# A change to a kernel

A Trainium2 kernel in raw Bass. Each change is traced through the code before it is run; then its result is given, and at the end why.

## The inputs

From the reference program:

~~~python
D_MODEL = 2048
BATCH = 1
SEQ = 512
DEPTH = 1
D_MIX = D_MODEL
W_POOL = D_MIX // 4
W_CONV = D_MIX // 4
W_DSA = D_MIX // 4
W_NSA = D_MIX - W_POOL - W_CONV - W_DSA
HEAD_DIM = 128
POOL_WINDOWS = (2, 4, 8, 16)
N_POOL_GROUPS = len(POOL_WINDOWS)
POOL_GROUP = W_POOL // N_POOL_GROUPS
CONV_WIDTH = 31
DSA_HEADS = W_DSA // HEAD_DIM
IDX_HEADS = 8
IDX_DIM = 64
DSA_TOPK_MAX = 256
NSA_HEADS = W_NSA // HEAD_DIM
NSA_CMP_BLOCK = 32
NSA_CMP_STRIDE = 16
NSA_SEL_BLOCK = 64
NSA_SEL_TOPK = 16
NSA_WINDOW = 512
Q_BLOCK = 128
D_FF = ((8 * D_MODEL + 3 * 256 - 1) // (3 * 256)) * 256
DN_ALPHA = (2 * DEPTH) ** 0.25
DN_BETA = (8 * DEPTH) ** -0.25
ATTN_SCALE = HEAD_DIM ** -0.5
IDX_SCALE = (IDX_HEADS * IDX_DIM) ** -0.5
IN_SIZES = (
    W_POOL,
    W_CONV, W_CONV,
    W_DSA, HEAD_DIM, HEAD_DIM,
    IDX_HEADS * IDX_DIM, IDX_DIM, IDX_HEADS,
    W_NSA,
    HEAD_DIM, HEAD_DIM,
    HEAD_DIM, HEAD_DIM,
    HEAD_DIM, HEAD_DIM,
    NSA_HEADS * 3,
)
def setup_inputs(seed: int = 0) -> dict:
    key = jax.random.key(seed)
    ks = jax.random.split(key, 24)
    L = DEPTH
    def nrm(k, shape, scale):
        return jax.random.normal(k, shape, jnp.float32) * scale
    return {
        'x': nrm(ks[0], (BATCH, SEQ, D_MODEL), 1.0),
        'w_in': nrm(ks[1], (L, D_MODEL, D_IN), D_MODEL ** -0.5),
        'w_out': nrm(ks[2], (L, D_MIX, D_MODEL), D_MIX ** -0.5 * DN_BETA),
        'pool_w': nrm(ks[3], (L, N_POOL_GROUPS, POOL_GROUP, POOL_GROUP), POOL_GROUP ** -0.5),
        'pool_scale': 1.0 + nrm(ks[4], (L, W_POOL), 0.1),
        'conv_w': nrm(ks[5], (L, CONV_WIDTH, W_CONV), CONV_WIDTH ** -0.5),
        'conv_b': nrm(ks[6], (L, W_CONV), 0.02),
        'conv_ln_g': 1.0 + nrm(ks[7], (L, W_CONV), 0.05),
        'conv_ln_b': nrm(ks[8], (L, W_CONV), 0.02),
        'conv_pw_w': nrm(ks[9], (L, W_CONV, W_CONV), W_CONV ** -0.5),
        'conv_pw_b': nrm(ks[10], (L, W_CONV), 0.02),
        'cmp_pos_k': nrm(ks[11], (L, NSA_CMP_BLOCK, HEAD_DIM), 0.1),
        'cmp_pos_v': nrm(ks[12], (L, NSA_CMP_BLOCK, HEAD_DIM), 0.1),
        'cmp_k_w1': nrm(ks[13], (L, NSA_CMP_BLOCK * HEAD_DIM, HEAD_DIM), (NSA_CMP_BLOCK * HEAD_DIM) ** -0.5),
        'cmp_k_w2': nrm(ks[14], (L, HEAD_DIM, HEAD_DIM), HEAD_DIM ** -0.5),
        'cmp_v_w1': nrm(ks[15], (L, NSA_CMP_BLOCK * HEAD_DIM, HEAD_DIM), (NSA_CMP_BLOCK * HEAD_DIM) ** -0.5),
        'cmp_v_w2': nrm(ks[16], (L, HEAD_DIM, HEAD_DIM), HEAD_DIM ** -0.5),
        'ln1_g': 1.0 + nrm(ks[17], (L, D_MODEL), 0.05),
        'ln1_b': nrm(ks[18], (L, D_MODEL), 0.02),
        'ln2_g': 1.0 + nrm(ks[19], (L, D_MODEL), 0.05),
        'ln2_b': nrm(ks[20], (L, D_MODEL), 0.02),
        'w_gate_up': nrm(ks[21], (L, D_MODEL, 2 * D_FF), D_MODEL ** -0.5),
        'w_down': nrm(ks[22], (L, D_FF, D_MODEL), D_FF ** -0.5 * DN_BETA),
    }
def setup_inputs(seed=0):
    import zlib
    import numpy as np
    out = dict(_drawn_inputs(seed))
    spreads = {}
    factors = {'conv_b': 8.0,
     'conv_ln_g': 6.256,
     'conv_ln_b': 24.303,
     'conv_pw_b': 8.0,
     'cmp_pos_k': 8.0,
     'cmp_pos_v': 7.445,
     'cmp_k_w1': 4.116,
     'cmp_k_w2': 4.119,
     'ln1_b': 2.731,
     'ln2_b': 2.875,
     'pool_scale': 3.813}
    for name, (base, spread) in spreads.items():
        noise = np.random.default_rng([zlib.crc32(name.encode()), seed]).standard_normal(out[name].shape)
        drawn = base * np.exp(spread * noise) if base else spread * noise
        out[name] = jnp.asarray(drawn.astype(out[name].dtype))
    for name, factor in factors.items():
        out[name] = (out[name] * factor).astype(out[name].dtype)
    return out
~~~

## The kernel

This version passes the check below. Parts that the changes do not touch are left out, as marked.

~~~python
from contextlib import ExitStack
import numpy as np
import concourse.bass as bass
from concourse import mybir
F32 = mybir.dt.float32
F32R = mybir.dt.float32r
ALU = mybir.AluOpType
ACT = mybir.ActivationFunctionType
AX = mybir.AxisListType
P = 128
SEQ = 512
D_MODEL = 2048
KT = D_MODEL // P
TT = SEQ // P
D_FF = 5632
HEADS = 4
IDX_HEADS, IDX_DIM = 8, 64
TOPK = min(256, SEQ // 4)
CONV_WIDTH = 31
CMP_BLOCK, CMP_STRIDE = 32, 16
N_CMP = (SEQ - CMP_BLOCK) // CMP_STRIDE + 1
ALPHA = 2.0 ** 0.25
LN_EPS = 1e-5
ATTN_SCALE = float(P) ** -0.5
IDX_SCALE = float(IDX_HEADS * IDX_DIM) ** -0.5
SLOPES_DSA = [2.0 ** -(2 * h + 1) for h in range(HEADS)]
SLOPES_NSA = [2.0 ** -(2 * h + 2) for h in range(HEADS)]
MASKED = -1e30
PICKED = -3e38
SLAB = 2048
C_POOL, C_A, C_G, C_DQ, C_IQ, C_IK, C_NQ, C_NG = 0, 512, 1024, 1536, 2304, 2816, 2888, 4168
W_IKW, W_NG = IDX_DIM + IDX_HEADS, 3 * HEADS
N_IDX, N_IKWG, N_CONV, N_POOL, N_QKV = 0, 4, 5, 13, 17
N_IN = 33
N_OUT = 16
FF_CHUNKS = D_FF // P
FF_GROUPS = FF_CHUNKS // 4
S_IQ, S_IKWG, S_CONV, S_SPARE, S_POOL, S_DQ, S_DK, S_DV, S_NQ = 0, 4, 5, 9, 10, 14, 18, 19, 20
S_CK, S_CV, S_SK, S_SV, S_WK, S_WV = 24, 25, 26, 27, 28, 29
N_SLOTS = 30
CONV_OUT = [S_SPARE, S_CONV, S_CONV + 1, S_CONV + 2]
VEC_ROWS = CONV_WIDTH + 5
V_CB, V_LG, V_LB, V_PB, V_PS = range(CONV_WIDTH, VEC_ROWS)
UNITS = [(S_DQ + h, S_DK, S_DV, SLOPES_DSA[h]) for h in range(HEADS)]
for _h in range(HEADS):
    UNITS += [(S_NQ + _h, S_SK, S_SV, SLOPES_NSA[_h]), (S_NQ + _h, S_WK, S_WV, SLOPES_NSA[_h])]
N_UNITS = len(UNITS)
N_TILES = N_UNITS * TT
SLAB_OF = {S_POOL + g: N_POOL + g for g in range(4)}
SLAB_OF.update({S_DQ + s: N_QKV + s for s in range(16)})
T_SLOTS = [S_IQ, S_IQ + 1, S_IQ + 2, S_IQ + 3, S_IKWG, S_CONV + 3]
RING = len(T_SLOTS)
TURN_LAG = RING - 1
WEIGH_LAG = TURN_LAG + 2
OUT_LAG = WEIGH_LAG + 1
LO_LAG = OUT_LAG + 1
PW_BANKS = [2, 3, 6, 7]
X1_BANKS = [0, 1, 2, 3, 6, 7]
SEL_OFF = [None, 0, 2 * P, 5 * P]
MIX_ORDER = list(range(4, 8)) + list(range(0, 4)) + list(range(8, 16))
def head_of(u):
    return u if u < HEADS else HEADS + (u - HEADS) // 2
def closes_head(u):
    return u < HEADS or (u - HEADS) % 2 == 1
def build(nc, x, w_in, w_out, pool_w, pool_scale, conv_w, conv_b, conv_ln_g, conv_ln_b, conv_pw_w,
          conv_pw_b, cmp_pos_k, cmp_pos_v, cmp_k_w1, cmp_k_w2, cmp_v_w1, cmp_v_w2, ln1_g, ln1_b,
          ln2_g, ln2_b, w_gate_up, w_down, out):
    with ExitStack() as ctx:
        def sb(name, shape, dt=F32, where=ctx):
            return where.enter_context(nc.sbuf_tensor(name, shape, dt))
        def sem(name):
            return ctx.enter_context(nc.semaphore(name))
        psum = ctx.enter_context(nc.psum_tensor("psum", [P, 8, SEQ], F32))
        act_hi = sb("act_hi", [P, KT, SEQ], F32R)
        act_lo = sb("act_lo", [P, KT, SEQ], F32R)
        w_hi = sb("w_hi", [P, 2, SLAB], F32R)
        w_lo = sb("w_lo", [P, 2, SLAB], F32R)
        raw = sb("raw", [P, 2, SLAB])
        stats = sb("stats", [P, TT, 4, 6])
        moments = sb("moments", [P, TT, 2])
        rstd = sb("rstd", [P, TT])
# ... lines 82 to 87 left out
            def sbm(name, shape):
                return sb(name, shape, F32, mixing)
# ... lines 90 to 113 left out
        acc = sb("acc", [P, TT, D_MODEL], F32, feed)
        ln_g = sb("ln_g", [P, D_MODEL], F32, feed)
        ln_b = sb("ln_b", [P, D_MODEL], F32, feed)
        h_hi = sb("h_hi", [P, 4, SEQ], F32R, feed)
        h_lo = sb("h_lo", [P, 4, SEQ], F32R, feed)
# ... lines 119 to 128 left out
        rstd_conv = proj[:, S_CONV + 3, :]
        tmp_a, tmp_b = blk[:, 0, 0:SEQ], blk[:, 0, SEQ:2 * SEQ]
        cmp_pT = blk[0:N_CMP, :, :].rearrange("c a b -> c (a b)").rearrange("c (h s) -> c h s", h=HEADS)
        late_hi = [act_hi[:, 4 * c:4 * c + 4, :].rearrange("p k n -> p (k n)") for c in range(2)]
        late_lo = [act_lo[:, 4 * c:4 * c + 4, :].rearrange("p k n -> p (k n)") for c in range(2)]
        raw_loaded = [sem(f"raw_loaded{i}") for i in range(2)]
        aux_used = sem("aux_used")
        split_begun = sem("split_begun")
        hi_done = sem("hi_done")
        split_done = sem("split_done")
        slab_done = sem("slab_done")
# ... lines 140 to 197 left out
        tile_done = sem("tile_done")
        tile_added = sem("tile_added")
        var_ready = sem("var_ready")
        std_done = sem("std_done")
        rstd_ready = sem("rstd_ready")
        xn_ready = sem("xn_ready")
        gained = sem("gained")
        x1_ready = [sem(f"x1_ready{i}") for i in range(TT)]
# ... lines 206 to 213 left out
        y_ready = [sem(f"y_ready{i}") for i in range(TT)]
# ... lines 215 to 221 left out
        N_AUX = 6
        FF0 = N_IN + N_OUT
        TILES0 = 8
        def copied(eng, n):
            eng.wait_ge(bank_free[n % 2], n // 2 + 1)
        def tile_ready(eng, group, slab, i):
            if i < TT - 1:
                eng.wait_ge(tile_done, group * (TT - 1) + (i + 1))
            else:
                eng.wait_ge(slab_done, slab + 1)
        def aux_slot(a):
            return (N_IN + a) % 2
        block = ctx.enter_context(nc.Block())
        @block.sync
        def _(sp):
            def load(slot, src, shape_k):
                dst = raw[:, slot, 0:shape_k * (SLAB // shape_k)].rearrange("p (k n) -> p k n", k=shape_k)
                nc.sync.dma_start(dst, src).then_inc(raw_loaded[slot], 16)
            def x_tile(i):
                nc.sync.dma_start(x_nat[:, i, :], x_dram[:, i, :]).then_inc(x_loaded[i], 16)
# ... lines 242 to 267 left out
            def pairs(count, first, column):
                with sp.Fori(0, count) as c:
                    sp.wait_ge(split_done, 2 * c + (first - 1))
                    load(1, win[:, :, bass.ds(c * (2 * P) + column, P)], KT)
                    sp.wait_ge(split_done, 2 * c + first)
                    load(0, win[:, :, bass.ds(c * (2 * P) + (column + P), P)], KT)
# ... lines 274 to 300 left out
            with sp.Fori(1, 4) as n:
                for kq in range(4):
                    sp.wait_ge(split_done, 4 * n + (N_IN + kq - 1))
                    load((kq + 1) % 2, wout[:, 4 * kq:4 * kq + 4, bass.ds(n * SEQ, SEQ)], 4)
            def gate_up(first, chunk):
                for u in range(2):
                    sp.wait_ge(split_done, first + (u - 1))
                    load((u + 1) % 2, wgu[:, :, bass.ds(chunk * P + u * D_FF, P)], KT)
            def down(first, group):
                for n in range(4):
                    sp.wait_ge(split_done, first + (n - 1))
                    load((n + 1) % 2, wdown[:, bass.ds(group * 4, 4), n * SEQ:(n + 1) * SEQ], 4)
            gate_up(FF0, 0)
            gate_up(FF0 + 2, 1)
            for i in range(TT):
                sp.wait_ge(x1_ready[i], 1)
            nc.sync.dma_start(ln_g[:, :], ln2_g.to_broadcast([P, D_MODEL])).then_inc(ln_loaded, 16)
            nc.sync.dma_start(ln_b[:, :], ln2_b.to_broadcast([P, D_MODEL])).then_inc(ln_loaded, 16)
            with sp.Fori(0, FF_GROUPS - 1) as g:
                gate_up(g * 12 + (FF0 + 4), g * 4 + 2)
# ... lines 321 to 331 left out
            for h in range(2):
                sp.wait_ge(y_ready[TT - 1], h + 1)
                cols = slice(h * D_MODEL // 2, (h + 1) * D_MODEL // 2)
                nc.sync.dma_start(out_dram[:, TT - 1, cols], acc[:, TT - 1, cols]).then_inc(stored, 16)
            sp.wait_ge(stored, 16 * (TT + 1))
        @block.gpsimd
        def _(pool):
            nc.gpsimd.memset(ident[:, :], 0.0).then_inc(const_ready, 1)
            pool.wait_ge(const_ready, 1)
            nc.gpsimd.affine_select(out=ident[:, :], in_=ident[:, :], compare_op=ALU.not_equal, fill=1.0,
                                    base=0, pattern=[[-1, P]], channel_multiplier=1).then_inc(ident_ready, 1)
            def split(slot, loads, n, words=SLAB):
                pool.wait_ge(raw_loaded[slot], loads)
                if not (isinstance(n, int) and n < 2):
                    pool.wait_ge(slab_done, n - 1)
                nc.gpsimd.sem_inc(split_begun, 1)
                nc.gpsimd.tensor_scalar(w_hi[:, slot, 0:words], raw[:, slot, 0:words], 1.0, 1.0,
                                        ALU.mult, ALU.mult).then_inc(hi_done, 1)
                pool.wait_ge(hi_done, n + 1)
                nc.gpsimd.tensor_tensor(w_lo[:, slot, 0:words], raw[:, slot, 0:words],
                                        w_hi[:, slot, 0:words].bitcast(F32), ALU.subtract).then_inc(split_done, 1)
            split(0, 16, 0)
            nc.gpsimd.iota(dist[:, :], pattern=[[1, SEQ]], base=-(SEQ - P), channel_multiplier=-1,
                           allow_small_or_imprecise_dtypes=True).then_inc(const_ready, 1)
            pool.wait_ge(const_ready, 2)
            nc.gpsimd.affine_select(out=dist[:, :], in_=dist[:, :], compare_op=ALU.is_ge, fill=MASKED,
                                    base=SEQ - P, pattern=[[-1, SEQ]], channel_multiplier=1).then_inc(const_ready, 1)
            nc.gpsimd.iota(cmp_dist[:, :], pattern=[[-P, TT], [CMP_STRIDE, N_CMP]], base=CMP_BLOCK - 1,
                           channel_multiplier=-1, allow_small_or_imprecise_dtypes=True).then_inc(const_ready, 1)
            pool.wait_ge(const_ready, 4)
            nc.gpsimd.affine_select(out=cmp_dist[:, :], in_=cmp_dist[:, :], compare_op=ALU.is_ge, fill=MASKED,
                                    base=-(CMP_BLOCK - 1), pattern=[[P, TT], [-CMP_STRIDE, N_CMP]],
# ... lines 364 to 381 left out
            def normalise(g):
                u, i = g // TT, g % TT
                p = proj[:, T_SLOTS[g % RING], 0:(i + 1) * P]
                inv = row_inv[:, g % RING:g % RING + 1]
                pool.wait_ge(inv_ready, g + 1)
                if u < HEADS:
                    ins = nc.gpsimd.tensor_scalar(p, p, inv, 1.0, ALU.mult, ALU.mult)
                else:
                    col = W_IKW + 3 * ((u - HEADS) // 2) + 1 + (u - HEADS) % 2
                    ins = nc.gpsimd.tensor_scalar(p, p, inv, iwg[:, i, col:col + 1], ALU.mult, ALU.mult)
                ins.then_inc(prob_ready, 1)
            def split_piece(m, c):
# ... lines 394 to 403 left out
                if c == 3:
                    pool.wait_ge(piece_lo, n_piece)
                    nc.gpsimd.sem_inc(hi_done, 1)
                    nc.gpsimd.sem_inc(split_done, 1)
            pool.wait_ge(gates_ready, 1)
            for g in range(N_TILES):
                normalise(g)
                if g >= TT and g % TT == 0 and g <= 8 * TT:
                    split_piece((g // TT - 1) // 4, (g // TT - 1) % 4)
            def split_pairs(first, end):
                with pool.Fori(first, end) as c:
                    split(1, c * 16 + (odd + 16), 2 * c + N_IN)
                    split(0, c * 16 + (even + 16), 2 * c + (N_IN + 1))
            def add_bias(i, half, done):
                pool.wait_ge(gained, TT * half + i + 1)
                nc.gpsimd.tensor_tensor(acc[:, i, :], acc[:, i, :], ln_b[:, :], ALU.add).then_inc(done[i], 1)
            ff_pair = N_OUT // 2
            split_pairs(1, ff_pair)
            split(1, odd + 16 * (ff_pair + 1), FF0)
            add_bias(0, 0, x1_ready)
            split(0, even + 16 * (ff_pair + 1), FF0 + 1)
            add_bias(2, 0, x1_ready)
            pairs = (N_OUT + 12 * FF_GROUPS) // 2
            split_pairs(ff_pair + 1, pairs - 1)
            n_late = N_IN + 2 * (pairs - 1)
            pool.wait_ge(slab_done, n_late - 2)
            for c, loads in ((0, odd + 16 * pairs), (1, even + 16 * pairs)):
                pool.wait_ge(raw_loaded[1 - c], loads)
                nc.gpsimd.tensor_scalar(late_hi[c], raw[:, 1 - c, :], 1.0, 1.0, ALU.mult, ALU.mult).then_inc(hi_done, 1)
                pool.wait_ge(hi_done, n_late + c + 1)
                nc.gpsimd.tensor_tensor(late_lo[c], raw[:, 1 - c, :], late_hi[c].bitcast(F32),
                                        ALU.subtract).then_inc(split_done, 1)
            for i in range(TT - 1):
                add_bias(i, 1, y_ready)
        @block.tensor
        def _(pe):
            def passes(out_ap, stat_hi, stat_lo, mov_hi, mov_lo, first, last):
                nc.tensor.matmul(out_ap, stat_hi, mov_hi, start=first, stop=False)
                nc.tensor.matmul(out_ap, stat_hi, mov_lo, start=False, stop=False)
                return nc.tensor.matmul(out_ap, stat_lo, mov_hi, start=False, stop=last)
            pe.wait_ge(ident_ready, 1)
            def turn_x(i):
                pe.wait_ge(x_loaded[i], 16)
                for q in range(4):
                    g = 4 * i + q
                    if g >= 6:
                        pe.wait_ge(xt_lo, g - 5)
                    for k in range(4):
                        mm = nc.tensor.transpose(psum[:, 2 + g % 6, k * P:(k + 1) * P],
                                                 x_nat[:, i, (4 * q + k) * P:(4 * q + k + 1) * P], ident[:, :])
                    mm.then_inc(xt_done, 1)
            def feature_slab(bank, slot, ready, m=P):
                pe.wait_ge(split_done, ready)
                for k in range(KT):
                    cols = slice(k * m, (k + 1) * m)
                    mm = passes(psum[0:m, bank, :], w_hi[:, slot, cols], w_lo[:, slot, cols],
                                act_hi[:, k, :], act_lo[:, k, :], k == 0, k == KT - 1)
                return mm
            def proj_slab(n, m=P, free=None):
                parity = n % 2 if isinstance(n, int) else None
                if free is not None:
                    pe.wait_ge(bank_free[parity], free)
                feature_slab(parity, parity, n + 1, m).then_inc(slab_done, 1)
            def proj_pairs(first, count):
                with pe.Fori(0, count) as c:
                    for b in (1, 0):
                        pe.wait_ge(bank_free[b], c + ((first - 1) // 2 + (1 - b)))
                        feature_slab(b, b, 2 * c + (first + 2 - b)).then_inc(slab_done, 1)
# ... lines 472 to 528 left out
            def aux_wait(a):
                slot = aux_slot(a)
                pe.wait_ge(raw_loaded[slot], 16 * (N_IN // 2 + (2 if slot == 0 else 0) + a // 2 + 1))
                return slot
# ... lines 533 to 570 left out
            def scores(g):
                q, k, _, _ = UNITS[g // TT]
                i = g % TT
                if g < 2:
                    pe.wait_ge(mix_split, 4)
                else:
                    pe.wait_ge(scored, g - 1)
                nc.tensor.matmul(psum[:, 2 + g % 2, 0:(i + 1) * P], proj[:, q, i * P:(i + 1) * P],
                                 proj[:, k, 0:(i + 1) * P], start=True, stop=True).then_inc(qk_done, 1)
            def turn(g):
                i = g % TT
                pe.wait_ge(prob_ready, g + 1)
                if g < 2:
                    pe.wait_ge(mix_split, 8)
                else:
                    pe.wait_ge(pt_ready, g - 1)
                for j in range(i + 1):
                    mm = nc.tensor.transpose(psum[:, 4 + g % 2, j * P:(j + 1) * P],
                                             proj[:, T_SLOTS[g % RING], j * P:(j + 1) * P], ident[:, :])
                mm.then_inc(tr_done, 1)
# ... lines 591 to 623 left out
                        mm.then_inc(cmp_t, 1)
            pe.wait_ge(mix_split, 16)
            nc.tensor.sem_inc(tile_added, TILES0)
            def token_slabs(bank0, slots, first, hi, lo, tiles, added):
                for s, slot in enumerate(slots):
                    pe.wait_ge(split_done, first + (s + 1))
                    for i in range(TT):
                        if s == 0:
                            pe.wait_ge(tile_added, added + (i + 1))
                        for k in range(4):
                            t = tiles * s + k
                            toks, cols = slice(i * P, (i + 1) * P), slice(k * SEQ, (k + 1) * SEQ)
                            out_ap = psum[:, bank0 + i, :]
                            first_mm = s == 0 and k == 0
                            last_mm = s == len(slots) - 1 and k == 3
                            nc.tensor.matmul(out_ap, hi[:, t, toks], w_hi[:, slot, cols], start=first_mm, stop=False)
                            nc.tensor.matmul(out_ap, lo[:, t, toks], w_hi[:, slot, cols], start=False, stop=False)
                            mm = nc.tensor.matmul(out_ap, hi[:, t, toks], w_lo[:, slot, cols],
                                                  start=False, stop=last_mm)
                        if i == TT - 1:
                            mm.then_inc(slab_done, 1)
                        elif s == len(slots) - 1:
                            mm.then_inc(tile_done, 1)
            with pe.Fori(0, 2) as c:
                for half in range(2):
                    token_slabs(4 * half, (1, 0, 1, 0), 8 * c + (N_IN + 4 * half), act_hi, act_lo, 4,
                                8 * c + 4 * half)
            def turn_x1(i):
                pe.wait_ge(x1_ready[i], 1)
                for q in range(4):
                    e = 4 * i + q
                    if e >= 6:
                        pe.wait_ge(x1_lo, e - 5)
                    for k in range(4):
                        mm = nc.tensor.transpose(psum[:, X1_BANKS[e % 6], k * P:(k + 1) * P],
                                                 acc[:, i, (4 * q + k) * P:(4 * q + k + 1) * P], ident[:, :])
                    mm.then_inc(x1_t, 1)
            def hidden(j, first, free=None):
                if free is not None:
                    pe.wait_ge(hid_ready, free)
                for u in range(2):
                    feature_slab(4 + 2 * (j % 2) + u, (u + 1) % 2, first + (u + 1)).then_inc(slab_done, 1)
            def down(first, group):
                pe.wait_ge(hid_lo, group * 4 + 4)
                for n in range(4):
                    token_slabs(0, ((n + 1) % 2,), first + n, h_hi, h_lo, 0,
                                group * 16 + (4 * n + TILES0 + 4 * 4 - 4))
            for half in range(2):
                turn_x1(2 * half)
                turn_x1(2 * half + 1)
                pe.wait_ge(x1_lo, 8 * half + 8)
                toks = slice(half * half_toks, (half + 1) * half_toks)
                for u in range(2):
                    pe.wait_ge(split_done, FF0 + 1 + u)
                    for k in range(KT):
                        cols = slice(k * P, (k + 1) * P)
                        mm = passes(psum[:, 4 + u, toks], w_hi[:, (u + 1) % 2, cols], w_lo[:, (u + 1) % 2, cols],
                                    act_hi[:, k, toks], act_lo[:, k, toks], k == 0, k == KT - 1)
                    if half == 1:
                        mm.then_inc(slab_done, 1)
            hidden(1, FF0 + 2)
            with pe.Fori(0, FF_GROUPS - 1) as g:
# ... lines 686 to 695 left out
            def token_tile(bank, i, w_h, w_l, ks):
                toks = slice(i * P, (i + 1) * P)
                for k in ks:
                    cols = slice(k * SEQ, (k + 1) * SEQ)
                    out_ap = psum[:, bank, :]
                    nc.tensor.matmul(out_ap, h_hi[:, k, toks], w_h[:, cols], start=k == 0, stop=False)
                    nc.tensor.matmul(out_ap, h_lo[:, k, toks], w_h[:, cols], start=False, stop=False)
                    mm = nc.tensor.matmul(out_ap, h_hi[:, k, toks], w_l[:, cols], start=False, stop=k == 3)
                return mm
# ... lines 705 to 723 left out
        def _(act):
# ... lines 725 to 730 left out
            def copy_out(n, slot, scale=1.0, rows=P):
                act.wait_ge(slab_done, n + 1)
                nc.scalar.activation(proj[0:rows, slot, :], psum[0:rows, n % 2, :], ACT.Copy,
                                     scale=scale).then_inc(bank_free[n % 2], 1)
            def conv_gate(c):
                n = N_CONV + 2 * c
                act.wait_ge(slab_done, n + 1)
                nc.scalar.activation(proj[:, S_CONV + c, :], psum[:, n % 2, :], ACT.Sigmoid)\
                    .then_inc(bank_free[n % 2], 1)
# ... lines 740 to 801 left out
            def exponentials(g):
                u, w = g // TT, (g % TT + 1) * P
                act.wait_ge(max_ready, g + 1)
                nc.scalar.activation(proj[:, T_SLOTS[g % RING], 0:w], proj[:, T_SLOTS[g % RING], 0:w], ACT.Exp,
                                     bias=neg_max[:, g % RING:g % RING + 1], scale=UNITS[u][3],
                                     accum_out=row_sum[:, g % RING:g % RING + 1]).then_inc(exp_done, 1)
            def turned(g):
                u, i = g // TT, g % TT
                act.wait_ge(tr_done, g + 1)
                if i == 0 and u >= 2:
                    act.wait_ge(pv_done, u - 1)
                dst = pt[:, u % 2, :].rearrange("p (b s) -> p b s", s=P)[:, i:i + 3 * i + 1:3, :]
                nc.scalar.copy(dst, psum[:, 4 + g % 2, 0:(i + 1) * P].rearrange("p (b s) -> p b s", s=P))\
                    .then_inc(pt_ready, 1)
            def head_out(u):
                if closes_head(u):
                    o = head_of(u)
                    act.wait_ge(pv_done, u + 1)
                    nc.scalar.copy(act_hi[:, MIX_ORDER[8 + o], :], psum[:, 6 + o % 2, :]).then_inc(mix_hi, 1)
            for g in range(N_TILES + OUT_LAG):
# ... lines 822 to 825 left out
                if g >= OUT_LAG and (g - OUT_LAG) % TT == TT - 1:
                    head_out((g - OUT_LAG) // TT)
            def deviation(i, half):
                act.wait_ge(var_ready, TT * half + i + 1)
                nc.scalar.activation(std[:, i:i + 1], moments[:, i, 1:2], ACT.Sqrt, bias=eps[:, :])\
                    .then_inc(std_done, 1)
            def normal(i, half):
                act.wait_ge(rstd_ready, TT * half + i + 1)
                nc.scalar.activation(acc[:, i, :], acc[:, i, :], ACT.Identity, bias=shift[:, i:i + 1],
                                     scale=rstd[:, i:i + 1]).then_inc(xn_ready, 1)
            deviation(0, 0)
            for i in range(1, TT):
                deviation(i, 0)
                normal(i - 1, 0)
            normal(TT - 1, 0)
            for i in range(TT):
                for q in range(4):
                    e = 4 * i + q
                    act.wait_ge(x1_t, e + 1)
                    nc.scalar.copy(act_hi[:, 4 * q:4 * q + 4, i * P:(i + 1) * P],
                                   psum[:, X1_BANKS[e % 6], :].rearrange("p (k s) -> p k s", k=4)).then_inc(x1_hi, 1)
            for i in range(TT):
                nc.scalar.mul(acc[:, i, :], acc[:, i, :], ALPHA).then_inc(scaled, 1)
            def gate(j, q, slab):
                act.wait_ge(slab_done, slab + 1)
                if not isinstance(q, int) or q >= 2:
                    act.wait_ge(hid_ready, q - 1)
                nc.scalar.activation(silu_g[:, j % 2, :], psum[:, 4 + 2 * (j % 2), :], ACT.Silu).then_inc(silu_done, 1)
            def hidden_hi(j, q):
                act.wait_ge(hid_ready, q + 1)
                nc.scalar.copy(h_hi[:, j % 4, :], hid[:, j % 2, :]).then_inc(hid_hi, 1)
            gate(0, 0, FF0)
            hidden_hi(0, 0)
# ... lines 859 to 878 left out
        def _(ve):
            chain = [0]
            def link(ins):
                chain[0] += 1
                ins.then_inc(dve, 1)
                ve.wait_ge(dve, chain[0])
# ... lines 885 to 898 left out
            def conv_value(c):
                n = N_CONV + 2 * c + 1
                copied(ve, n - 1)
                ve.wait_ge(slab_done, n + 1)
                nc.vector.tensor_tensor(proj[:, S_CONV + c, :], psum[:, n % 2, :], proj[:, S_CONV + c, :],
                                        ALU.mult).then_inc(bank_free[n % 2], 1)
# ... lines 905 to 998 left out
            def mix_lo(m, bank, **affine):
                lo, hi = act_lo[:, MIX_ORDER[m], :], act_hi[:, MIX_ORDER[m], :].bitcast(F32)
                ve.wait_ge(mix_hi, m + 1)
                if affine:
                    ins = nc.vector.scalar_tensor_tensor(out=lo, in0=psum[:, bank, :], in1=hi, op1=ALU.subtract,
                                                         **affine)
                else:
                    ins = nc.vector.tensor_tensor(lo, psum[:, bank, :], hi, ALU.subtract)
                ins.then_inc(mix_split, 1)
# ... lines 1008 to 1039 left out
            def inverse(g):
                inv = row_inv[:, g % RING:g % RING + 1]
                ve.wait_ge(exp_done, g + 1)
                link(nc.vector.tensor_scalar(inv, row_sum[:, g % RING:g % RING + 1], 1e-30, None, ALU.max))
                nc.vector.reciprocal(inv, inv).then_inc(inv_ready, 1)
            def compressed_probs():
                ve.wait_ge(cmp_exp, HEADS)
                link(nc.vector.tensor_reduce(cmp_r[:, :], rows, AX.X, ALU.add))
                link(nc.vector.tensor_scalar(cmp_r[:, :], cmp_r[:, :], 1e-30, None, ALU.max))
                link(nc.vector.reciprocal(cmp_r[:, :], cmp_r[:, :]))
                gates = iwg[:, :, W_IKW:].rearrange("p i (h b) -> p h i b", b=3)[:, :, :, 0]
                r = cmp_r[:, :].rearrange("p (h i) -> p h i", h=HEADS)
                link(nc.vector.tensor_tensor(r, r, gates, ALU.mult))
                nc.vector.tensor_tensor(rows, rows, cmp_r[:, :].unsqueeze(2).to_broadcast([P, 16, N_CMP]),
                                        ALU.mult).then_inc(cmp_prob, 1)
# ... lines 1055 to 1070 left out
            def add_out(n, i):
                cols = acc[:, i, n * SEQ:(n + 1) * SEQ]
                tile_ready(ve, n, N_IN + 4 * n + 3, i)
                nc.vector.scalar_tensor_tensor(out=cols, in0=cols, scalar=ALPHA, in1=psum[:, 4 * (n % 2) + i, :],
                                               op0=ALU.mult, op1=ALU.add).then_inc(tile_added, 1)
                ve.wait_ge(tile_added, TILES0 + 4 * n + i + 1)
                link(nc.vector.bn_stats(stats[:, i, n, :], cols))
            def add_down(group, slab, n, i, with_stats=False):
                cols = acc[:, i, n * SEQ:(n + 1) * SEQ]
                tile_ready(ve, group * 4 + (4 + n), slab + n, i)
                nc.vector.tensor_tensor(cols, cols, psum[:, i, :], ALU.add).then_inc(tile_added, 1)
                if with_stats:
                    ve.wait_ge(tile_added, group * 16 + (TILES0 + 16 + 4 * n + i + 1))
                    link(nc.vector.bn_stats(stats[:, i, n, :], cols))
            def moments_of(i):
                nc.vector.bn_aggr(moments[:, i, :], stats[:, i, :, :].rearrange("p n s -> p (n s)"))\
                    .then_inc(var_ready, 1)
            def rstd_of(i, half):
                ve.wait_ge(std_done, TT * half + i + 1)
                link(nc.vector.reciprocal(rstd[:, i:i + 1], std[:, i:i + 1]))
                nc.vector.scalar_tensor_tensor(out=shift[:, i:i + 1], in0=moments[:, i, 0:1], scalar=-1.0,
                                               in1=rstd[:, i:i + 1], op0=ALU.mult, op1=ALU.mult)\
                    .then_inc(rstd_ready, 1)
            def gain(i, half):
                ve.wait_ge(xn_ready, TT * half + i + 1)
                nc.vector.tensor_tensor(acc[:, i, :], acc[:, i, :], ln_g[:, :], ALU.mult).then_inc(gained, 1)
            def bias(i, half, done):
                ve.wait_ge(gained, TT * half + i + 1)
                nc.vector.tensor_tensor(acc[:, i, :], acc[:, i, :], ln_b[:, :], ALU.add).then_inc(done[i], 1)
            def x1_split(i):
                for q in range(4):
                    e = 4 * i + q
                    here = (slice(None), slice(4 * q, 4 * q + 4), slice(i * P, (i + 1) * P))
                    ve.wait_ge(x1_hi, e + 1)
                    nc.vector.tensor_tensor(act_lo[here],
                                            psum[:, X1_BANKS[e % 6], :].rearrange("p (k s) -> p k s", k=4),
                                            act_hi[here].bitcast(F32), ALU.subtract).then_inc(x1_lo, 1)
            ve.wait_ge(resid_loaded, 16)
            for n in range(3):
                for i in range(TT):
                    add_out(n, i)
            ve.wait_ge(ln_loaded, 32)
            for i in range(TT):
                add_out(3, i)
                moments_of(i)
                if i >= 1:
                    rstd_of(i - 1, 0)
                if i >= 2:
                    gain(i - 2, 0)
            rstd_of(3, 0)
            bias(1, 0, x1_ready)
            x1_split(0)
            x1_split(1)
            gain(2, 0)
            gain(3, 0)
            bias(3, 0, x1_ready)
            x1_split(2)
            x1_split(3)
            def hidden(j, q, slab):
                ve.wait_ge(slab_done, slab + 1)
                ve.wait_ge(silu_done, q + 1)
                if not isinstance(q, int) or q >= 2:
                    ve.wait_ge(hid_lo, q - 1)
                nc.vector.tensor_tensor(hid[:, j % 2, :], psum[:, 5 + 2 * (j % 2), :], silu_g[:, j % 2, :],
                                        ALU.mult).then_inc(hid_ready, 1)
            def hidden_lo(j, q):
                ve.wait_ge(hid_hi, q + 1)
                nc.vector.tensor_tensor(h_lo[:, j % 4, :], hid[:, j % 2, :], h_hi[:, j % 4, :].bitcast(F32),
                                        ALU.subtract).then_inc(hid_lo, 1)
# ... lines 1140 to 1166 left out
            for i in range(TT):
                for n in (2, 3):
                    if i < TT - 1:
                        ve.wait_ge(tile_done, finished + 2 * i + (n - 2) + 1)
                    else:
                        ve.wait_ge(slab_done, slab + n + 1)
                    cols = acc[:, i, n * SEQ:(n + 1) * SEQ]
                    nc.vector.tensor_tensor(cols, cols, psum[:, 4 * (n - 2) + i, :], ALU.add).then_inc(tile_added, 1)
                    ve.wait_ge(tile_added, added + 2 * i + (n - 2) + 1)
                    link(nc.vector.bn_stats(stats[:, i, n, :], cols))
                moments_of(i)
                if i >= 1:
                    gain(i - 1, 1)
                rstd_of(i, 1)
            last_t = TT - 1
            ve.wait_ge(rstd_ready, 2 * TT)
            for h in range(2):
                cols = slice(h * D_MODEL // 2, (h + 1) * D_MODEL // 2)
                y = acc[:, last_t, cols]
                link(nc.vector.scalar_tensor_tensor(out=y, in0=y, scalar=moments[:, last_t, 0:1], in1=ln_g[:, cols],
                                                    op0=ALU.subtract, op1=ALU.mult))
                nc.vector.scalar_tensor_tensor(out=y, in0=y, scalar=rstd[:, last_t:last_t + 1], in1=ln_b[:, cols],
                                               op0=ALU.mult, op1=ALU.add).then_inc(y_ready[last_t], 1)
_INS = ["x", "w_in", "w_out", "pool_w", "pool_scale", "conv_w", "conv_b", "conv_ln_g", "conv_ln_b",
        "conv_pw_w", "conv_pw_b", "cmp_pos_k", "cmp_pos_v", "cmp_k_w1", "cmp_k_w2", "cmp_v_w1",
        "cmp_v_w2", "ln1_g", "ln1_b", "ln2_g", "ln2_b", "w_gate_up", "w_down"]
def kernel(**inputs):
# ... lines 1194 to 1197 left out
    for name in _INS:
        a = np.ascontiguousarray(inputs[name])
        arrays[f"in_{name}"] = a
        args.append(nc.dram_tensor(f"in_{name}", a.shape, mybir.dt.from_np(a.dtype), kind="ExternalInput").ap())
    out = nc.dram_tensor("out", (1, SEQ, D_MODEL), F32, kind="ExternalOutput").ap()
# ... lines 1203 to 1206 left out
~~~

## The check

Each version is built for the chip and then run in the instruction-level simulator with its race detector on. The run must end, and the outputs must be finite and agree with the reference within bounds. A version can fail by a data race, a semaphore race, a deadlock, NaN or inf, wrong values, a read of memory that it has not written, or a refusal by the build. The simulator fills memory that was never written with NaN and refuses most reads of bytes that still belong to an earlier tile.

## Change 1, to the kernel above

~~~diff
--- before.py
+++ after.py
@@ -129,6 +129,7 @@
         rstd_conv = proj[:, S_CONV + 3, :]
         tmp_a, tmp_b = blk[:, 0, 0:SEQ], blk[:, 0, SEQ:2 * SEQ]
         cmp_pT = blk[0:N_CMP, :, :].rearrange("c a b -> c (a b)").rearrange("c (h s) -> c h s", h=HEADS)
+        spare_slot = (h_hi[:, :, :].rearrange("p k n -> p (k n)"), h_lo[:, :, :].rearrange("p k n -> p (k n)"))
         late_hi = [act_hi[:, 4 * c:4 * c + 4, :].rearrange("p k n -> p (k n)") for c in range(2)]
         late_lo = [act_lo[:, 4 * c:4 * c + 4, :].rearrange("p k n -> p (k n)") for c in range(2)]
         raw_loaded = [sem(f"raw_loaded{i}") for i in range(2)]
@@ -229,6 +230,8 @@
                 eng.wait_ge(tile_done, group * (TT - 1) + (i + 1))
             else:
                 eng.wait_ge(slab_done, slab + 1)
+        def affine_count(i, half):
+            return i - 1 if half == 0 else i + 3
         def aux_slot(a):
             return (N_IN + a) % 2
         block = ctx.enter_context(nc.Block())
@@ -340,16 +343,19 @@
             pool.wait_ge(const_ready, 1)
             nc.gpsimd.affine_select(out=ident[:, :], in_=ident[:, :], compare_op=ALU.not_equal, fill=1.0,
                                     base=0, pattern=[[-1, P]], channel_multiplier=1).then_inc(ident_ready, 1)
-            def split(slot, loads, n, words=SLAB):
+            def split(slot, loads, n, words=SLAB, dst=None, used=-1):
+                hi, lo = dst or (w_hi[:, slot, 0:words], w_lo[:, slot, 0:words])
                 pool.wait_ge(raw_loaded[slot], loads)
-                if not (isinstance(n, int) and n < 2):
-                    pool.wait_ge(slab_done, n - 1)
+                if used == -1 and not (isinstance(n, int) and n < 2):
+                    used = n - 1
+                if not (isinstance(used, int) and used <= 0):
+                    pool.wait_ge(slab_done, used)
                 nc.gpsimd.sem_inc(split_begun, 1)
-                nc.gpsimd.tensor_scalar(w_hi[:, slot, 0:words], raw[:, slot, 0:words], 1.0, 1.0,
-                                        ALU.mult, ALU.mult).then_inc(hi_done, 1)
+                nc.gpsimd.tensor_scalar(hi, raw[:, slot, 0:words], 1.0, 1.0, ALU.mult, ALU.mult)\
+                    .then_inc(hi_done, 1)
                 pool.wait_ge(hi_done, n + 1)
-                nc.gpsimd.tensor_tensor(w_lo[:, slot, 0:words], raw[:, slot, 0:words],
-                                        w_hi[:, slot, 0:words].bitcast(F32), ALU.subtract).then_inc(split_done, 1)
+                nc.gpsimd.tensor_tensor(lo, raw[:, slot, 0:words], hi.bitcast(F32), ALU.subtract)\
+                    .then_inc(split_done, 1)
             split(0, 16, 0)
             nc.gpsimd.iota(dist[:, :], pattern=[[1, SEQ]], base=-(SEQ - P), channel_multiplier=-1,
                            allow_small_or_imprecise_dtypes=True).then_inc(const_ready, 1)
@@ -415,24 +421,20 @@
                     split(1, c * 16 + (odd + 16), 2 * c + N_IN)
                     split(0, c * 16 + (even + 16), 2 * c + (N_IN + 1))
             def add_bias(i, half, done):
-                pool.wait_ge(gained, TT * half + i + 1)
+                pool.wait_ge(gained, affine_count(i, half))
                 nc.gpsimd.tensor_tensor(acc[:, i, :], acc[:, i, :], ln_b[:, :], ALU.add).then_inc(done[i], 1)
             ff_pair = N_OUT // 2
-            split_pairs(1, ff_pair)
-            split(1, odd + 16 * (ff_pair + 1), FF0)
-            add_bias(0, 0, x1_ready)
-            split(0, even + 16 * (ff_pair + 1), FF0 + 1)
+            split_pairs(1, ff_pair - 1)
+            split(1, odd + 16 * ff_pair, FF0 - 2)
+            split(0, even + 16 * ff_pair, FF0 - 1, dst=spare_slot, used=0)
+            split(0, even + 16 * (ff_pair + 1), FF0, used=FF0 - 2)
+            split(1, odd + 16 * (ff_pair + 1), FF0 + 1, used=FF0)
             add_bias(2, 0, x1_ready)
             pairs = (N_OUT + 12 * FF_GROUPS) // 2
             split_pairs(ff_pair + 1, pairs - 1)
             n_late = N_IN + 2 * (pairs - 1)
-            pool.wait_ge(slab_done, n_late - 2)
             for c, loads in ((0, odd + 16 * pairs), (1, even + 16 * pairs)):
-                pool.wait_ge(raw_loaded[1 - c], loads)
-                nc.gpsimd.tensor_scalar(late_hi[c], raw[:, 1 - c, :], 1.0, 1.0, ALU.mult, ALU.mult).then_inc(hi_done, 1)
-                pool.wait_ge(hi_done, n_late + c + 1)
-                nc.gpsimd.tensor_tensor(late_lo[c], raw[:, 1 - c, :], late_hi[c].bitcast(F32),
-                                        ALU.subtract).then_inc(split_done, 1)
+                split(1 - c, loads, n_late + c, dst=(late_hi[c], late_lo[c]), used=n_late - 2)
             for i in range(TT - 1):
                 add_bias(i, 1, y_ready)
         @block.tensor
@@ -624,7 +626,7 @@
                         mm.then_inc(cmp_t, 1)
             pe.wait_ge(mix_split, 16)
             nc.tensor.sem_inc(tile_added, TILES0)
-            def token_slabs(bank0, slots, first, hi, lo, tiles, added):
+            def token_slabs(bank0, slots, first, hi, lo, tiles, added, stops=True):
                 for s, slot in enumerate(slots):
                     pe.wait_ge(split_done, first + (s + 1))
                     for i in range(TT):
@@ -635,29 +637,49 @@
                             toks, cols = slice(i * P, (i + 1) * P), slice(k * SEQ, (k + 1) * SEQ)
                             out_ap = psum[:, bank0 + i, :]
                             first_mm = s == 0 and k == 0
-                            last_mm = s == len(slots) - 1 and k == 3
+                            last_mm = stops and s == len(slots) - 1 and k == 3
                             nc.tensor.matmul(out_ap, hi[:, t, toks], w_hi[:, slot, cols], start=first_mm, stop=False)
                             nc.tensor.matmul(out_ap, lo[:, t, toks], w_hi[:, slot, cols], start=False, stop=False)
                             mm = nc.tensor.matmul(out_ap, hi[:, t, toks], w_lo[:, slot, cols],
                                                   start=False, stop=last_mm)
                         if i == TT - 1:
                             mm.then_inc(slab_done, 1)
-                        elif s == len(slots) - 1:
+                        elif stops and s == len(slots) - 1:
                             mm.then_inc(tile_done, 1)
-            with pe.Fori(0, 2) as c:
-                for half in range(2):
-                    token_slabs(4 * half, (1, 0, 1, 0), 8 * c + (N_IN + 4 * half), act_hi, act_lo, 4,
-                                8 * c + 4 * half)
+            for n in range(3):
+                token_slabs(4 * (n % 2), (1, 0, 1, 0), N_IN + 4 * n, act_hi, act_lo, 4, 4 * n)
+            token_slabs(4, (1, 0), N_IN + 12, act_hi, act_lo, 4, 12, stops=False)
             def turn_x1(i):
                 pe.wait_ge(x1_ready[i], 1)
                 for q in range(4):
                     e = 4 * i + q
                     if e >= 6:
                         pe.wait_ge(x1_lo, e - 5)
+                    elif e >= 4:
+                        pe.wait_ge(tile_added, TILES0 + 12 + (e - 2) + 1)
                     for k in range(4):
                         mm = nc.tensor.transpose(psum[:, X1_BANKS[e % 6], k * P:(k + 1) * P],
                                                  acc[:, i, (4 * q + k) * P:(4 * q + k + 1) * P], ident[:, :])
                     mm.then_inc(x1_t, 1)
+            last_slabs = ((8, w_hi[:, 1, :], w_lo[:, 1, :]), (12,) + spare_slot)
+            pe.wait_ge(split_done, FF0 - 1)
+            for i in range(TT):
+                if i == TT - 1:
+                    turn_x1(0)
+                for s, (t, w_h, w_l) in enumerate(last_slabs):
+                    if s == 1:
+                        pe.wait_ge(split_done, FF0)
+                    for k in range(4):
+                        toks, cols = slice(i * P, (i + 1) * P), slice(k * SEQ, (k + 1) * SEQ)
+                        out_ap = psum[:, 4 + i, :]
+                        nc.tensor.matmul(out_ap, act_hi[:, t + k, toks], w_h[:, cols], start=False, stop=False)
+                        nc.tensor.matmul(out_ap, act_lo[:, t + k, toks], w_h[:, cols], start=False, stop=False)
+                        mm = nc.tensor.matmul(out_ap, act_hi[:, t + k, toks], w_l[:, cols],
+                                              start=False, stop=s == 1 and k == 3)
+                    if i == TT - 1:
+                        mm.then_inc(slab_done, 1)
+                    elif s == 1:
+                        mm.then_inc(tile_done, 1)
             def hidden(j, first, free=None):
                 if free is not None:
                     pe.wait_ge(hid_ready, free)
@@ -668,17 +690,19 @@
                 for n in range(4):
                     token_slabs(0, ((n + 1) % 2,), first + n, h_hi, h_lo, 0,
                                 group * 16 + (4 * n + TILES0 + 4 * 4 - 4))
+            turn_x1(1)
             for half in range(2):
-                turn_x1(2 * half)
-                turn_x1(2 * half + 1)
                 pe.wait_ge(x1_lo, 8 * half + 8)
                 toks = slice(half * half_toks, (half + 1) * half_toks)
-                for u in range(2):
-                    pe.wait_ge(split_done, FF0 + 1 + u)
+                for v in range(2):
+                    u = 1 - v if half == 0 else v
+                    pe.wait_ge(split_done, FF0 + 1 + v)
                     for k in range(KT):
                         cols = slice(k * P, (k + 1) * P)
-                        mm = passes(psum[:, 4 + u, toks], w_hi[:, (u + 1) % 2, cols], w_lo[:, (u + 1) % 2, cols],
+                        mm = passes(psum[:, 4 + u, toks], w_hi[:, 1 - u, cols], w_lo[:, 1 - u, cols],
                                     act_hi[:, k, toks], act_lo[:, k, toks], k == 0, k == KT - 1)
+                        if half == 0 and v == 1 and k in (KT // 2 - 1, 3 * KT // 4 - 1):
+                            turn_x1(2 if k < KT // 2 else 3)
                     if half == 1:
                         mm.then_inc(slab_done, 1)
             hidden(1, FF0 + 2)
@@ -833,17 +857,22 @@
                 act.wait_ge(rstd_ready, TT * half + i + 1)
                 nc.scalar.activation(acc[:, i, :], acc[:, i, :], ACT.Identity, bias=shift[:, i:i + 1],
                                      scale=rstd[:, i:i + 1]).then_inc(xn_ready, 1)
-            deviation(0, 0)
-            for i in range(1, TT):
-                deviation(i, 0)
-                normal(i - 1, 0)
-            normal(TT - 1, 0)
-            for i in range(TT):
+            def x1_high(i):
                 for q in range(4):
                     e = 4 * i + q
                     act.wait_ge(x1_t, e + 1)
                     nc.scalar.copy(act_hi[:, 4 * q:4 * q + 4, i * P:(i + 1) * P],
                                    psum[:, X1_BANKS[e % 6], :].rearrange("p (k s) -> p k s", k=4)).then_inc(x1_hi, 1)
+            deviation(0, 0)
+            deviation(1, 0)
+            x1_high(0)
+            deviation(2, 0)
+            x1_high(1)
+            deviation(3, 0)
+            normal(2, 0)
+            normal(3, 0)
+            x1_high(2)
+            x1_high(3)
             for i in range(TT):
                 nc.scalar.mul(acc[:, i, :], acc[:, i, :], ALPHA).then_inc(scaled, 1)
             def gate(j, q, slab):
@@ -1092,11 +1121,21 @@
                                                in1=rstd[:, i:i + 1], op0=ALU.mult, op1=ALU.mult)\
                     .then_inc(rstd_ready, 1)
             def gain(i, half):
-                ve.wait_ge(xn_ready, TT * half + i + 1)
+                ve.wait_ge(xn_ready, affine_count(i, half))
                 nc.vector.tensor_tensor(acc[:, i, :], acc[:, i, :], ln_g[:, :], ALU.mult).then_inc(gained, 1)
             def bias(i, half, done):
-                ve.wait_ge(gained, TT * half + i + 1)
+                ve.wait_ge(gained, affine_count(i, half))
                 nc.vector.tensor_tensor(acc[:, i, :], acc[:, i, :], ln_b[:, :], ALU.add).then_inc(done[i], 1)
+            def centre(i, cols, count):
+                ve.wait_ge(var_ready, count)
+                y = acc[:, i, cols]
+                link(nc.vector.scalar_tensor_tensor(out=y, in0=y, scalar=moments[:, i, 0:1], in1=ln_g[:, cols],
+                                                    op0=ALU.subtract, op1=ALU.mult))
+            def scale_and_shift(i, cols, count, done):
+                ve.wait_ge(rstd_ready, count)
+                y = acc[:, i, cols]
+                nc.vector.scalar_tensor_tensor(out=y, in0=y, scalar=rstd[:, i:i + 1], in1=ln_b[:, cols],
+                                               op0=ALU.mult, op1=ALU.add).then_inc(done[i], 1)
             def x1_split(i):
                 for q in range(4):
                     e = 4 * i + q
@@ -1110,17 +1149,20 @@
                 for i in range(TT):
                     add_out(n, i)
             ve.wait_ge(ln_loaded, 32)
-            for i in range(TT):
+            for i in range(2):
                 add_out(3, i)
                 moments_of(i)
-                if i >= 1:
-                    rstd_of(i - 1, 0)
-                if i >= 2:
-                    gain(i - 2, 0)
+                centre(i, slice(0, D_MODEL), i + 1)
+                rstd_of(i, 0)
+                scale_and_shift(i, slice(0, D_MODEL), i + 1, x1_ready)
+            x1_split(0)
+            add_out(3, 2)
+            moments_of(2)
+            add_out(3, 3)
+            moments_of(3)
+            x1_split(1)
+            rstd_of(2, 0)
             rstd_of(3, 0)
-            bias(1, 0, x1_ready)
-            x1_split(0)
-            x1_split(1)
             gain(2, 0)
             gain(3, 0)
             bias(3, 0, x1_ready)
@@ -1178,15 +1220,10 @@
                 if i >= 1:
                     gain(i - 1, 1)
                 rstd_of(i, 1)
-            last_t = TT - 1
-            ve.wait_ge(rstd_ready, 2 * TT)
             for h in range(2):
                 cols = slice(h * D_MODEL // 2, (h + 1) * D_MODEL // 2)
-                y = acc[:, last_t, cols]
-                link(nc.vector.scalar_tensor_tensor(out=y, in0=y, scalar=moments[:, last_t, 0:1], in1=ln_g[:, cols],
-                                                    op0=ALU.subtract, op1=ALU.mult))
-                nc.vector.scalar_tensor_tensor(out=y, in0=y, scalar=rstd[:, last_t:last_t + 1], in1=ln_b[:, cols],
-                                               op0=ALU.mult, op1=ALU.add).then_inc(y_ready[last_t], 1)
+                centre(TT - 1, cols, 2 * TT)
+                scale_and_shift(TT - 1, cols, 2 * TT, y_ready)
 _INS = ["x", "w_in", "w_out", "pool_w", "pool_scale", "conv_w", "conv_b", "conv_ln_g", "conv_ln_b",
         "conv_pw_w", "conv_pw_b", "cmp_pos_k", "cmp_pos_v", "cmp_k_w1", "cmp_k_w2", "cmp_v_w1",
         "cmp_v_w2", "ln1_g", "ln1_b", "ln2_g", "ln2_b", "w_gate_up", "w_down"]
~~~

### Trace

1. Hunks, in order.
- `spare_slot`: views over `h_hi` and `h_lo`, `[P, 2048]` each.
- `affine_count`: a new count for `xn_ready` and `gained`.
- Pool `split`: new `dst` and `used` arguments.
- Pool tail: slabs 47, 48, 49, 50 are written out one by one. Slab 48 goes to `spare_slot`, slab 49 now comes from raw slot 0 and slab 50 from raw slot 1. One `add_bias` goes, and the late splits use `split`.
- PE: `token_slabs` gets `stops`. The last output group is open-coded on banks 4-7, with `turn_x1(0)` inside it. The first FF chunk runs up before gate in half 0, with turns 2 and 3 inside it.
- ACT: `x1_high`, with `normal` only for tiles 2 and 3.
- VE: `centre` and `scale_and_shift` finish tiles 0 and 1. `add_out(3, ·)` is reordered. The last tile's tail uses the new helpers.
- No hunk touches the `block.sync` body.

2. Numbers: N_IN = 33, N_OUT = 16, FF0 = 49, `ff_pair` = 8. `split_pairs(1, 7)` has c = 1..6: slabs 35..46. Before, c = 7 gave slab 47 with `odd + 128` loads. The new line `split(1, odd + 16 * ff_pair, FF0 - 2)` gives the same 47 and the same 128, and waits `slab_done >= 46`.

3. Slab 48 with `used=0`: is `spare_slot` free? `h_hi` and `h_lo` belong to the feed phase. The preceding split waited for `slab_done >= 46`, and output slabs start only after PE's `pe.wait_ge(mix_split, 16)`. The first later writer is `hidden_hi(0, 0)`, behind `gate(0, 0, FF0)`, which needs `slab_done` 50. Slab 48's reads end at `slab_done` 49, so the borrowed buffer is safe by these lines. The operands are F32R SBUF views on Pool, and `bitcast(F32)` on such a view was already used for `late_hi`.

4. Weight slots. Slab 49 overwrites w slot 0, last used by slab 46, so `used=FF0 - 2` = 47 is the right count. Slab 50 overwrites slot 1, last used by slab 47, and `used=FF0` = 49 is more than enough. PE reads `w_hi[:, 1 - u, cols]`: up (u = 1) from slot 0 after `split_done >= 50`, gate (u = 0) from slot 1 after 51. That agrees with Pool's new order.

5. The raw side: does SP's load order still match? SP's lines are
`sp.wait_ge(split_done, first + (u - 1))`
`load((u + 1) % 2, wgu[...chunk * P + u * D_FF...], KT)`.
For `gate_up(FF0, 0)`, first = 49. At u = 0 it waits `split_done >= 48` and loads gate 0 into raw slot 1. At u = 1 it waits 49 and loads up 0 into raw slot 0. For `gate_up(FF0 + 2, 1)`, first = 51. At u = 0 it waits `split_done >= 50` and loads gate 1 into raw slot 1. At u = 1 it waits 51 and loads up 1 into raw slot 0.

6. Against Pool's new sequence:
- Slab 47 from raw 1 takes `split_done` to 48. SP sends gate 0 to raw 1.
- Slab 48 from raw 0 takes it to 49. SP sends up 0 to raw 0.
- `split(0, even + 16 * (ff_pair + 1), FF0, used=FF0 - 2)` reads raw 0 (up 0) and takes it to 50.
- SP, at 50, sends gate 1 to raw slot 1.
- Only now does Pool run `split(1, odd + 16 * (ff_pair + 1), FF0 + 1, used=FF0)`, which reads raw slot 1 expecting gate 0.

In the version before, 50 meant that raw 1 had been split, because slab 49 came from slot 1. Now 50 means that raw 0 has been split. Nothing SP waits for follows Pool's read of gate 0: that read ends only at `split_done` 51.

7. Can another wait hold gate 1 back? Between the two `gate_up` calls SP has no other instruction. The waits on `x1_ready` come after both. Pool's own wait `slab_done >= 49` stands before its read, which delays the read further and not the DMA. So the DMA write of `raw[:, 1, :]` and Pool's `tensor_scalar` and `tensor_tensor` reads of the same bytes are unordered on every schedule.

8. A further point. Before, Pool waited on gate 0's `raw_loaded[1]` before raising `split_done` to 50, so SP's wait covered that load. Now Pool has not waited on it by then. The gate 0 and gate 1 loads are thus two DMA writes to one buffer with no direct wait between them. Both also add 16 to `raw_loaded[1]`. In time, gate 0 was issued two splits earlier and should long have landed.

9. Up 1 into raw 0 waits 51, after raw 0 was split at 50: ordered. Later pairs return to slot 1 then slot 0. The late splits use raw `1 - c`, with `used = n_late - 2`: the same threshold as the removed wait.

10. PE's last group. Banks 4-7 are opened by `token_slabs(4, (1, 0), 45, ..., 12, stops=False)`. That call waits `tile_added` 13..16, which frees those banks, and reads slabs 45 and 46. The continuation reads slab 47 from w slot 1 and slab 48 from the spare buffers, with `start=False`. `slab_done` rises once for each of the four slabs. `tile_done` rises for tiles 0..2 only, at s = 1, so the counts stay whole.

11. `turn_x1(0)` uses banks 0-3. `x1_ready[0]` follows all of VE's `add_out(2, ·)`, so those banks are drained. Tile 1 at e = 4 and 5 uses banks 6 and 7 and waits `tile_added` 23 and 24: exactly `add_out(3, 2)` and `add_out(3, 3)`. VE reaches those after `x1_split(0)`, which needs only turn 0 and ACT's `x1_high(0)`. No cycle appears there.

12. Affine counts: `normal(2)` and `normal(3)` make `xn_ready` 1 and 2, and `affine_count` gives 1 and 2. In half 1, `i + 3` gives 3, 4, 5 for i = 0..2. `centre` waits `var_ready`, is linked, and `scale_and_shift` waits `rstd_ready`. Those agree.

13. Weighing: the PE, ACT and VE rearrangement closes on its counts. The swapped raw slots for slabs 49 and 50, beside an unchanged loader, leave gate 1's DMA unordered with Pool's read. This holds on every schedule and comes before any output exists. Wrong gate weights could follow. The forecast is a data race on `raw[:, 1, :]`.

Verdict before the run: it fails with a data race (chance of passing: 4 in 100).

### Result

The version failed with a data race.

~~~text
RaceCondition: Single-core race (core 0)
READ(raw) without proper synchronization with prior op WRITE(raw) that updates raw_loaded1 to 464, but this READ only waited on raw_loaded1 >= 448. The prior op is SDMA packets on HWDGE queue of SP (qSPDynamicHW) engines 0,1,2,3,4,5,6,7,8,9,10,11,12,13,14,15 (#73 on engine 0).
Prior Instruction I-251 :  SP DMACopy wait:S[split_done]>=50 out=[dt.float32@raw_set+2048:[[4096, 128], [128, 16], [1, 128]]] in=[dt.float32@in_w_gate_up_set+128:[[11264, 128], [1441792, 16], [1, 128]]] queue=qSPDynamicHW mode=Copy oob_is_err=True cce_op=AluOpType.bypass single_packet=False ant_dge_precooked=True  update:S[raw_loaded1]+=16
Current Instruction I-676 :  PL TensorScalarPtr out=[dt.float32r@w_hi_set+2048:[[4096, 128], [1, 2048]]] in=[dt.float32@raw_set+2048:[[4096, 128], [1, 2048]], 1, 1] op0=AluOpType.mult reverse0=False op1=AluOpType.mult reverse1=False apply_transpose=False is_tensor_scalar_addr=False is_scalar_tensor_tensor=False is_tensor_tensor_scan=False negate_second_output=False  update:S[hi_done]++1
~~~

## Trying a fix

Step 6 found it. SP's I-251 is gate 1's load, released at `split_done` 50 and raising `raw_loaded1` to 464; Pool's I-676 is slab 50's `tensor_scalar`, covered only to gate 0's 448. Gate 1 must wait for `split_done` 51.

~~~diff
--- before.py
+++ after.py
@@ -315,4 +315,5 @@
                     load((n + 1) % 2, wdown[:, bass.ds(group * 4, 4), n * SEQ:(n + 1) * SEQ], 4)
             gate_up(FF0, 0)
+            sp.wait_ge(split_done, FF0 + 2)
             gate_up(FF0 + 2, 1)
             for i in range(TT):
~~~

`FF0 + 2` is 51, raised after Pool's last read of gate 0, so gate 1's write and its `raw_loaded[1]` increment follow both. Up 1 already waited for 51. The new wait depends on `slab_done` 49, reached through output loads SP issued earlier and the first norm's loads, likely issued earlier too; no cycle appears. Later loads keep their order. The remaining risk is a fault in the PE, ACT or VE rearrangement that the race hid. Chance of passing: 88 in 100.

The patched version passed the check.

The pass confirms that the wait for 51 closes the reported race and that no further fault shows in this check; the patched version was not run on a chip. It is a cure. Gate 1's load gives up its overlap with slab 50's split and its wait for `slab_done` 49. Another place, not run here, is the order of the second pair: up 1 at 50, then gate 1 at 51. That the first norm's loads precede this wait rests on left-out lines.

## Why change 1 failed

The rule is in the code: a raw slot may be reloaded only after the split that reads it, and a `split_done` value protects the slot only if it is raised by that split or by a later one.

In the kernel before the change slab 49 came from slot 1, so 50 meant that slot 1 had been read and that gate 0's load had been waited on. With slab 49 from slot 0, 50 means neither.

A chip could be harmed too. Pool also waits for `slab_done` 49 before its read of gate 0, leaving time for gate 1 to overwrite gate 0.

The trace in hindsight. Step 6 decided it, on the loader counts of step 5.

Step 6 is too broad in "Nothing SP waits for follows Pool's read of gate 0". SP's load of up 1 waits for `split_done` 51, which does follow it, as steps 5 and 9 say. The true statement is that nothing gate 1's load waits for follows that read.

The pass supports the PE, ACT and VE counts of steps 10 to 12 in the simulator.

The deciding steps 5 to 7 rest on printed lines. Step 3 does not wholly: that the mixing phase is done with the bytes of `h_hi` and `h_lo` by `mix_split` 16 depends on allocations and accesses in left-out lines. Step 12's half 1 depends on ACT's `normal` calls there, which are left out too.

To carry over. When a change swaps which ring slot a consumer reads first, recompute what each value of the shared progress count means to the unchanged loader. Its wait must still come after the read of the slot that it is about to refill.
